# A change to a kernel

A Trainium2 kernel in raw Bass. Each change is traced through the code before it is run; then its result is given, and at the end why.

## The inputs

From the reference program:

~~~python
D_MODEL = 1024
BATCH = 1
SEQ = 256
DEPTH = 1
CHUNK = 64
D_CONV = 3 * D_MODEL // 4
CONV_WIDTH = 31
D_SSM = D_MODEL // 4
SSM_GROUP = 16
N_SSM_GROUPS = D_SSM // SSM_GROUP
SSM_STATE = 64
D_IN = 2 * D_CONV + D_SSM + 2 * D_MODEL
N_EXPERTS = 32
TOP_K = 4
D_FF_EXPERT = D_MODEL
SWIGLU_LIMIT = 7.0
SWIGLU_ALPHA = 1.702
MOE_BLOCK = 256
NORM_EPS = 1e-6
kernel_name = "hybrid_conformer_s5_moe_block"
_drawn_inputs = setup_inputs
def setup_inputs(seed: int = 0) -> dict:
    key = jax.random.key(seed)
    ks = jax.random.split(key, 32)
    f32 = jnp.float32
    L, D, G, P, H = DEPTH, D_MODEL, N_SSM_GROUPS, SSM_STATE, SSM_GROUP
    E, F = N_EXPERTS, D_FF_EXPERT
    def nrm(k, shape, scale):
        return jax.random.normal(k, shape, f32) * scale
    log_step = jax.random.uniform(ks[9], (L, G), f32, math.log(1e-3), math.log(1e-1))
    a_re = -0.5 + nrm(ks[7], (L, G, P), 0.01)
    a_im = math.pi * jnp.arange(P, dtype=f32)[None, None, :] + nrm(ks[8], (L, G, P), 0.01)
    return {
        "x": nrm(ks[0], (BATCH, SEQ, D), 1.0),
        "norm_mix_g": 1.0 + nrm(ks[1], (L, D), 0.05),
        "w_in": nrm(ks[2], (L, D, D_IN), D ** -0.5),
        "conv_w": nrm(ks[3], (L, CONV_WIDTH, D_CONV), CONV_WIDTH ** -0.5),
        "conv_b": nrm(ks[4], (L, D_CONV), 0.02),
        "conv_ln_g": 1.0 + nrm(ks[5], (L, D_CONV), 0.05),
        "conv_ln_b": nrm(ks[6], (L, D_CONV), 0.02),
        "w_conv_out": nrm(ks[10], (L, D_CONV, D), D_CONV ** -0.5),
        "ssm_a_re": a_re,
        "ssm_a_im": a_im,
        "ssm_log_step": log_step,
        "ssm_b_re": nrm(ks[11], (L, G, P, H), (2 * H) ** -0.5),
        "ssm_b_im": nrm(ks[12], (L, G, P, H), (2 * H) ** -0.5),
        "ssm_c_re": nrm(ks[13], (L, G, H, P), (2 * P) ** -0.5),
        "ssm_c_im": nrm(ks[14], (L, G, H, P), (2 * P) ** -0.5),
        "ssm_d": nrm(ks[15], (L, D_SSM), 1.0),
        "w_ssm_glu": nrm(ks[16], (L, D_SSM, D_SSM), D_SSM ** -0.5),
        "b_ssm_glu": nrm(ks[17], (L, D_SSM), 0.02),
        "w_ssm_out": nrm(ks[18], (L, D_SSM, D), D_SSM ** -0.5),
        "w_out": nrm(ks[19], (L, D, D), D ** -0.5),
        "norm_ffn_g": 1.0 + nrm(ks[20], (L, D), 0.05),
        "w_router": nrm(ks[21], (L, D, E), D ** -0.5),
        "b_router": nrm(ks[22], (L, E), 0.01),
        "w_gate_up": nrm(ks[23], (L, E, D, 2 * F), D ** -0.5),
        "b_gate_up": nrm(ks[24], (L, E, 2 * F), 0.02),
        "w_down": nrm(ks[25], (L, E, F, D), F ** -0.5),
        "b_down": nrm(ks[26], (L, E, D), 0.02),
        "norm_final_g": 1.0 + nrm(ks[27], (D,), 0.05),
    }
def setup_inputs(seed=0):
    import zlib
    import numpy as np
    out = dict(_drawn_inputs(seed))
    spreads = {}
    factors = {'conv_ln_b': 2.916,
     'ssm_a_re': 64.0,
     'b_ssm_glu': 7.726,
     'b_gate_up': 5.38,
     'b_down': 6.171,
     'ssm_a_im': 2.75,
     'ssm_b_re': 4.07,
     'ssm_b_im': 5.884,
     'ssm_c_re': 3.614,
     'ssm_c_im': 3.244}
    for name, (base, spread) in spreads.items():
        noise = np.random.default_rng([zlib.crc32(name.encode()), seed]).standard_normal(out[name].shape)
        drawn = base * np.exp(spread * noise) if base else spread * noise
        out[name] = __import__('jax').numpy.asarray(drawn.astype(out[name].dtype))
    for name, factor in factors.items():
        out[name] = (out[name] * factor).astype(out[name].dtype)
    return out
~~~

## The kernel

This version passes the check below. Parts that the changes do not touch are left out, as marked.

~~~python
import itertools
import numpy as np
import concourse.bass as bass
from concourse import mybir
from contextlib import ExitStack
F32 = mybir.dt.float32
BF16 = mybir.dt.bfloat16
I32 = mybir.dt.int32
U32 = mybir.dt.uint32
ALU = mybir.AluOpType
ACT = mybir.ActivationFunctionType
AX = mybir.AxisListType
D = 1024
T = 256
TT = T // 128
KD = D // 128
DC = 768
KC = DC // 128
W = 31
DS = 256
G, P, H = 16, 64, 16
ST = G * P // 128
E = 32
TOPK = 4
FF = 1024
CAP = 64
MORE = T // CAP - 1
EPS = 1e-6
CH = 2048
SLOTS = 24
PER = 12
# ... lines 32 to 36 left out
C2 = float(np.float32(np.round((TWO_PI - C1) * 2 ** 20) / 2 ** 20))
C3 = float(TWO_PI - C1 - C2)
ROUND = 12582912.0
SCAN_TAPS = 8
# ... lines 41 to 47 stand in the diff
AGAIN_STEPS = 6
MORE_STEPS = MORE * BLOCK_STEPS + AGAIN_STEPS
def build(nc, x, norm_mix_g, w_in, conv_w, conv_b, conv_ln_g, conv_ln_b, w_conv_out,
          ssm_a_re, ssm_a_im, ssm_log_step, ssm_b_re, ssm_b_im, ssm_c_re, ssm_c_im, ssm_d,
          w_ssm_glu, b_ssm_glu, w_ssm_out, w_out, norm_ffn_g, w_router, b_router,
          w_gate_up, b_gate_up, w_down, b_down, norm_final_g, out):
    with ExitStack() as ctx:
        def sb(name, shape, dt=F32):
            return ctx.enter_context(nc.sbuf_tensor(name, shape, dt))
        def sem(name):
            return ctx.enter_context(nc.semaphore(name))
        ring = sb("ring", [128, SLOTS * CH])
        def at(slot, n, off=0):
            return ring[:, slot * CH + off:slot * CH + off + n]
        def grid(ap, *dims):
            names = "abcd"[:len(dims)]
            sizes = {c: d for c, d in zip(names[1:], dims[1:])}
            return ap.rearrange(f"p ({' '.join(names)}) -> p {' '.join(names)}", **sizes)
# ... lines 66 to 81 left out
        PADT = T + W - 1
# ... lines 83 to 102 left out
        area = sb("area", [128, 3584])
        hT = grid(area[:, 0:2048], KD, T)
        uT = grid(area[:, 2048:2560], 2, T)
        q_pool = grid(area[:, 2560:3072], 2, T)
        diag = grid(area[:, 2688:2944], TT, 128)
        rstd_all = area[:, 3072:3328]
        sig_a = grid(area[:, 3072:3584], 2, T)
        mean, rstdc = area[:, 3072:3328], area[:, 3328:3584]
# ... lines 111 to 118 stand in the diff
        gate = sb("gate", [128, TT, E + 1])
        pick = sb("pick", [128, TT, CAP])
# ... lines 121 to 128 stand in the diff
        numf = spread[0:1, :, :, :].rearrange("p t d s -> p (t d s)")[:, 0:3 * E + 1]
        late = spread[:, :, :, :].rearrange("p t d s -> p (t d s)")
        par = late[:, 0:54]
        taps = grid(late[:, 54:54 + KC * W], KC, W)
# ... lines 133 to 146 left out
        bank = [ctx.enter_context(nc.psum_tensor(f"bank{i}", [128, 512], F32)) for i in range(8)]
# ... lines 148 to 154 left out
        ss, rstd, ss4 = sm[:, 0:2], sm[:, 2:4], sm[:, 4:8]
        top_sum, neg_top = sm[:, 8:10], sm[:, 10:12]
# ... lines 157 to 166 left out
        wconv_in = sem("wconv_in")
        wssm_in = sem("wssm_in")
        wout_in = sem("wout_in")
        ffn_in = sem("ffn_in")
# ... lines 171 to 177 stand in the diff
        consts = sem("consts")
        params_pe = sem("params_pe")
        params_sb = sem("params_sb")
        x_sq = sem("x_sq")
# ... lines 182 to 243 left out
        gmT_sb = sem("gmT_sb")
        nums_ready = sem("nums_ready")
        biasb_ready = sem("biasb_ready")
        pick_ready = sem("pick_ready")
        h_pe = sem("h_pe")
        h_row = sem("h_row")
        hT_pe = sem("hT_pe")
        h_T = sem("h_T")
        chunk_used = sem("chunk_used")
        g_clip = sem("g_clip")
        g_sig = sem("g_sig")
        act_ready = sem("act_ready")
        spT_pe = sem("spT_pe")
        spT_sb = sem("spT_sb")
        aT_pe = sem("aT_pe")
        a_T = sem("a_T")
        y_row = sem("y_row")
        spread_ready = sem("spread_ready")
        lin_ready = sem("lin_ready")
        swi = sem("swi")
        passed = sem("passed")
        step = sem("step")
        x2_pe = sem("x2_pe")
# ... lines 267 to 273 stand in the diff
        dn_v = w_down[0].rearrange("e (p k) n -> e p k n", p=128)
        @block.sync
        def _(sp):
            for t in range(TT):
# ... lines 278 to 280 left out
            for src, n in ((norm_mix_g, 8), (conv_b, 6), (conv_ln_g, 6), (conv_ln_b, 6), (ssm_d, 2), (b_ssm_glu, 2)):
                sp.dma_start(par_rows[r0:r0 + n, :], src[0].rearrange("(k p) -> k p", p=128)).then_inc(par_in, 16)
                r0 += n
            for src in (ssm_a_re, ssm_a_im):
                sp.dma_start(par_rows[r0:r0 + ST, :], src[0].rearrange("(t g) p -> t (g p)", g=2)).then_inc(par_in, 16)
# ... lines 286 to 294 left out
            for ri, src in enumerate((ssm_b_re, ssm_b_im)):
                sp.dma_start(ssb[:, ri, :, :], src[0].rearrange("(t g) p h -> (g p) t h", g=2)).then_inc(ssm_in, 16)
            for ri, src in enumerate((ssm_c_re, ssm_c_im)):
                sp.dma_start(cld[:, ri, :, :], src[0].rearrange("(c g) h p -> (g h) c p", c=2)).then_inc(c_in, 16)
# ... lines 299 to 309 left out
            def load(e, j, half, n=1, signal=None):
                room = at(half * PER + j, n * CH)
                c = j - KD
                if c < 0:
                    src, dst = gu_v[e, :, j:j + n, :], grid(room, n, CH)
                else:
                    src, dst = dn_v[e, :, 2 * c:2 * c + 2 * n, :], grid(room, 2 * n, D)
                sp.dma_start(dst, src).then_inc(quad_in[(half * PER + j) // 4] if signal is None else signal, 16)
            sp.wait_ge(y_pe, ST)
            sp.dma_start(gffn, norm_ffn_g.to_broadcast([128, D])).then_inc(ffn_in, 16)
# ... lines 320 to 333 left out
            for h in range(2):
                sp.dma_start(bdown[h], b_down[0, :, h * 512:h * 512 + 512]).then_inc(down_in, 16)
# ... lines 336 to 344 left out
            for j in (1, 2, 3, 4):
                sp.wait_ge(wout_used, j)
                load(1, j, 1)
            load(1, 5, 1)
            sp.wait_ge(logits_pe, TT)
            load(1, 6, 1)
            sp.wait_ge(top8, TT)
            load(1, 7, 1)
            sp.wait_ge(gates_ready, TT)
# ... lines 354 to 383 stand in the diff
        def _(pool):
            own = [0]
            def link(ins):
                own[0] += 1
                ins.then_inc(pool_own, 1)
                pool.wait_ge(pool_own, own[0])
            g = nc.gpsimd
            link(g.memset(ident[:, :], 0.0))
# ... lines 392 to 412 left out
            for ri in range(2):
                for ct in range(2):
                    ins = g.tensor_tensor(grid(at(23, 128, (2 * ct + ri) * 128), 2, P),
                                          cld[:, ri, ct, :].unsqueeze(1).to_broadcast([128, 2, P]),
                                          pmask[:, ri, :].unsqueeze(2).to_broadcast([128, 2, P]), ALU.mult)
            ins.then_inc(raw_ready, 1)
# ... lines 419 to 426 left out
            for ri in range(2):
                for ct in range(2):
                    ins = g.tensor_tensor(grid(at(11, 128, (2 * ct + ri) * 128), 4, 2, H),
                                          bbar[:, ri, 4 * ct:4 * ct + 4, :].unsqueeze(2).to_broadcast([128, 4, 2, H]),
                                          hmask.unsqueeze(1).unsqueeze(3).to_broadcast([128, 4, 2, H]), ALU.mult)
            ins.then_inc(raw_ready, 1)
# ... lines 433 to 472 left out
            g.memset(gate[:, :, E:E + 1], 0.0).then_inc(consts, 1)
# ... lines 474 to 478 left out
        def _(act):
# ... lines 480 to 482 left out
            for t in range(TT):
                act.wait_ge(x_in[t], 16)
                s.activation(squares[:, t, :], x_sb[:, t, :], ACT.Square, accum_out=ss[:, t:t + 1]).then_inc(x_sq, 1)
            act.wait_ge(var_x, 1)
            s.activation(rstd, ss, ACT.Sqrt).then_inc(std_x, 1)
            act.wait_ge(params_pe, 1)
            s.activation(par[:, :], bank[7][:, 0:54], ACT.Copy).then_inc(params_sb, 1)
            act.wait_ge(spread_pe, 1)
            s.activation(rstd_all, bank[6][:, 0:T], ACT.Copy).then_inc(rstd_sb, 1)
# ... lines 492 to 505 left out
            def take(n):
                c = ORDER[n]
                src = win_bank(n)[:, :]
                act.wait_ge(win_pe, n + 1)
                if c in (3, 4, 5):
                    if c > 3:
                        act.wait_ge(win_dve, c - 3)
                    s.activation(sig_a, grid(src, 2, T), ACT.Sigmoid).then_inc(win_act, 1)
                elif c == 6:
                    s.activation(uT, grid(src, 2, T), ACT.Copy).then_inc(win_act, 1)
                elif c < 11:
                    s.activation(gateC[:, 2 * (c - 7):2 * (c - 7) + 2, :], grid(src, 2, T), ACT.Sigmoid).then_inc(win_act, 1)
                else:
                    s.activation(gateS[:, 2 * (c - 11):2 * (c - 11) + 2, :], grid(src, 2, T), ACT.Sigmoid).then_inc(win_act, 1)
            def bu_copy(t):
# ... lines 521 to 523 left out
                s.activation(bu[t % 2], grid(bank[t % 2][:, :], 2, T), ACT.Copy).then_inc(bu_sb, 1)
            act.wait_ge(rawT_pe, 1)
            s.activation(cT, grid(bank[0][:, :], 2, 2, 128), ACT.Copy).then_inc(rawT_sb, 1)
            take(2)
            act.wait_ge(rawT_pe, 2)
            s.activation(bT, grid(bank[1][:, :], 2, 2, 128), ACT.Copy).then_inc(rawT_sb, 1)
# ... lines 530 to 544 left out
            for k in range(KC):
                act.wait_ge(centred, k + 1)
                s.activation(silu[:, k, :], conv[:, k, :], ACT.Square).then_inc(conv_sq, 1)
# ... lines 548 to 552 left out
            s.activation(rstdc, rstdc, ACT.Sqrt).then_inc(std_c, 1)
# ... lines 554 to 557 left out
            for t in range(TT):
# ... lines 559 to 562 left out
                for h in (1, 0):
                    if h == 0:
                        act.wait_ge(h_ready, 2 * t + 1)
                    s.activation(area[:, 512 * h:512 * h + 512], bank[2 * t + h][:, :], ACT.Square,
                                 accum_out=ss4[:, 2 * t + h:2 * t + h + 1]).then_inc(x1_sq, 1)
                act.wait_ge(h2T_pe, 2 * t + 1)
                s.activation(h2T[:, t, 0:4, :], grid(bank[4 + 2 * t][:, :], 4, 128), ACT.Copy).then_inc(h2T_act, 1)
                act.wait_ge(var_h, t + 1)
                s.activation(rstd[:, t:t + 1], ss[:, t:t + 1], ACT.Sqrt).then_inc(std_h, 1)
                act.wait_ge(top8, t + 1)
                s.activation(pe4[:, t, :], v8[:, t, 0:TOPK], ACT.Exp, bias=neg_top[:, t:t + 1],
                             accum_out=top_sum[:, t:t + 1]).then_inc(probs, 1)
            def h_row_copy():
# ... lines 576 to 645 stand in the diff
            own = [0]
            def link(ins):
                own[0] += 1
                ins.then_inc(dve_own, 1)
                dve.wait_ge(dve_own, own[0])
            def var_of_sum(n):
                return v.tensor_scalar(ss, ss, 1.0 / n, EPS, ALU.mult, ALU.add)
            dve.wait_ge(x_sq, TT)
            var_of_sum(D).then_inc(var_x, 1)
# ... lines 655 to 657 left out
            for t in range(TT):
                v.tensor_scalar(diag[:, t, :], ident[:, :], rstd[:, t:t + 1], None, ALU.mult).then_inc(diag_ready, 1)
# ... lines 660 to 668 left out
            v.tensor_scalar(kk, kk, -ROUND, None, ALU.add).then_inc(dve_th, 1)
# ... lines 670 to 675 left out
            v.tensor_scalar(ra, ra, -1.0, TWO_PI / 4, ALU.mult, ALU.add).then_inc(dve_rr, 1)
# ... lines 677 to 701 left out
            v.tensor_tensor(bbar[:, 1, :, :], bbar[:, 1, :, :], btmp[:, :, :], ALU.add).then_inc(dve_f, 1)
# ... lines 703 to 709 left out
            def gated_half(m):
# ... lines 711 to 716 left out
                ins = v.tensor_tensor(vT[:, m, W - 1:PADT], sig_a[:, m, :], half_bank[1][m], ALU.mult)
                if m == 0:
                    link(ins)
                else:
                    ins.then_inc(win_dve, 1)
                    dve.wait_ge(win_dve, 1)
            last_tap = {}
            def tap(k, w):
                src, acc = vT[:, k, w:w + T], bank[2][:, k % 2 * T:k % 2 * T + T]
                if w == 0:
                    if k >= 2:
                        dve.wait_ge(conv_done, k - 1)
                    ins = v.tensor_scalar(acc, src, taps[:, k, 0:1], p_cb[:, k:k + 1], ALU.mult, ALU.add)
                else:
                    dve.wait_ge(dve_own, last_tap[k])
                    ins = v.scalar_tensor_tensor(conv[:, k, :] if w == W - 1 else acc, src, taps[:, k, w:w + 1], acc,
                                                 ALU.mult, ALU.add)
                if w == W - 1:
                    ins.then_inc(conv_done, 1)
                else:
                    own[0] += 1
                    last_tap[k] = own[0]
                    ins.then_inc(dve_own, 1)
# ... lines 740 to 758 left out
            for t in range(ST):
# ... lines 760 to 772 left out
                v.tensor_tensor(xs[t % NX][:, 1, :], xs[t % NX][:, 1, :], zz[:, 0, :], ALU.add).then_inc(states, 1)
# ... lines 774 to 789 left out
            v.tensor_scalar(rstdc, bank[1][:, 0:T], 1.0 / DC, EPS, ALU.mult, ALU.add).then_inc(var_c, 1)
# ... lines 791 to 799 left out
            v.tensor_copy(biasb[0:32, :], bias32[0:32, :]).then_inc(biasb_ready, 1)
# ... lines 801 to 806 left out
            for j in range(4):
                dve.wait_ge(conv_pe, j + 1)
                link(v.tensor_tensor(gateC[:, 2 * j:2 * j + 2, :], gateC[:, 2 * j:2 * j + 2, :],
                                     grid(bank[4 + j][:, :], 2, T), ALU.mult))
                v.tensor_tensor(gateC[:, 2 * j:2 * j + 2, :], gateC[:, 2 * j:2 * j + 2, :], gateS[:, 2 * j:2 * j + 2, :],
                                ALU.add).then_inc(mixed, 1)
# ... lines 813 to 824 stand in the diff
                    if h == 1:
                        dve.wait_ge(x1_sq, 2 * t + 1)
                    p, c = slice(h * 64, h * 64 + 64), slice(h * 512, h * 512 + 512)
                    v.tensor_tensor(dst[:, p, :], grid(gffn[:, c], 64, KD), grid(bank[2 * t + h][:, :], 64, KD),
                                    ALU.mult).then_inc(h_ready, 1)
            def gates(t):
                dve.wait_ge(probs, t + 1)
                link(v.reciprocal(top_sum[:, t:t + 1], top_sum[:, t:t + 1]))
# ... lines 833 to 835 left out
                v.tensor_reduce(gate[:, t, 0:E], selv[:, t].rearrange("p k e -> p e k"), AX.X, ALU.add).then_inc(gates_ready, 1)
# ... lines 837 to 839 left out
            for t in range(TT):
# ... lines 841 to 846 left out
                row_var(t).then_inc(var_h, 1)
# ... lines 848 to 854 left out
                v.tensor_scalar(neg_top[:, t:t + 1], v8[:, t, 0:1], -1.0, None, ALU.mult).then_inc(top8, 1)
# ... lines 856 to 859 left out
                v.tensor_reduce(mask[:, t, :], selv[:, t].rearrange("p k e -> p e k"), AX.X, ALU.add).then_inc(mask_ready, 1)
# ... lines 861 to 866 left out
            def picks(e, slot, buf):
                for t in range(TT):
                    v.tensor_scalar(pick[:, t, :], slot, rank[:, t, bass.ds(e, 1)], rstd[:, t:t + 1], ALU.is_equal, ALU.mult)
                return v.tensor_copy(onehot[:, buf, :], esel[:, bass.ds(e, 1)].to_broadcast([96, CAP]))
            def spreads(e, slot):
                both = slot.unsqueeze(1).to_broadcast([128, 2, CAP])
                for t in range(TT):
                    last = v.tensor_scalar(spread[:, t, :, :], both, rank[:, t, bass.ds(e, 1)], gate[:, t, bass.ds(e, 1)],
                                           ALU.is_equal, ALU.mult)
                return last
            def clip_gate():
                return v.tensor_scalar(gc, bank[4][:, :], 7.0, None, ALU.min)
            def clip_lin():
                return v.tensor_scalar(lc, bank[5][:, :], 7.0, -7.0, ALU.min, ALU.max)
            def lin_times_gate():
                return v.scalar_tensor_tensor(lc, lc, 1.0, gc, ALU.add, ALU.mult)
            def times_sigmoid():
                return v.tensor_tensor(gc.rearrange("a (k p) -> a p k", k=KD), grid(lc, 64, KD), grid(sg, 64, KD), ALU.mult)
            first = iota[:, 0:CAP]
            picks(0, first, 0).then_inc(pick_ready, 1)
            gates(1)
            over_f, upto, before_f = numf[:, 0:E], numf[:, E + 1:2 * E + 1], numf[:, 2 * E + 1:3 * E + 1]
            link(v.tensor_scalar(over_f, bank[5][0:1, 2 * E:3 * E], float(CAP), None, ALU.is_gt))
            link(v.tensor_tensor_scan(upto, over_f, over_f, 0.0, ALU.add, ALU.bypass))
            link(v.tensor_tensor(before_f, upto, over_f, ALU.subtract))
            v.tensor_copy(nums[:, 0:E], over_f).then_inc(step, 1)
            v.tensor_copy(nums[:, E:2 * E], before_f)
            v.tensor_copy(nums[:, 2 * E:2 * E + 1], upto[:, E - 1:E]).then_inc(nums_ready, 1)
# ... lines 895 to 943 stand in the diff
            pe.wait_ge(consts, 1)
            for t in range(TT):
                pe.wait_ge(x_in[t], 16)
                for k in range(KD):
                    tr(bank[k // 2][:, (k % 2) * T + t * 128:(k % 2) * T + t * 128 + 128],
                       x_sb[:, t, k * 128:k * 128 + 128], ident[:, :])
            pe.wait_ge(par_in, 16 * 9)
            pe.wait_ge(ls_rows, 1)
            tr(bank[7][:, 0:54], par_rows[:, :], ident[0:54, 0:54]).then_inc(params_pe, 1)
# ... lines 953 to 1127 left out
            mm(bank[5][0:1, 2 * E:3 * E], ones[:, 0:1], mask[:, 1, :], start=False, stop=True).then_inc(cum_pe, 1)
            stay_warm(WARM[3], 4)
            def down_bias(n):
                return mm(bank[n][:, :], gmT[:, n // 2 * 128:n // 2 * 128 + 128], bdown[n % 2],
                          start=False, stop=False, skip_group_check=True)
# ... lines 1133 to 1142 left out
            def act_transposes():
                for k in range(KD):
                    for h in range(2):
                        r, c = slice(64 * h, 64 * h + 64), slice(k * 64, k * 64 + 64)
                        last = mm(bank[4][r, c], gc[r, c], ident[r, r], start=True, stop=True)
                return last
            def spread_transposes():
                for t in range(TT):
# ... lines 1151 to 1160 stand in the diff
                for b in range(2):
                    for h in range(2):
                        mm(bank[4 + b][64 * h:64 * h + 64, :], onehot[:, buf, :], biasb[:, (2 * b + h) * 512:(2 * b + h + 1) * 512],
                           start=True, stop=False)
                for k in range(KD):
                    if uses is not None:
                        arrived(half, k, uses)
                    w = at(half * PER + k, CH)
                    for b in range(2):
                        for h in range(2):
                            last = mm(bank[4 + b][64 * h:64 * h + 64, :], heT[:, k % 4, k // 4 * 64:k // 4 * 64 + 64],
                                      w[:, b * FF + h * 512:b * FF + h * 512 + 512], start=False, stop=(k == KD - 1))
# ... lines 1173 to 1195 stand in the diff
                if not first:
                    pe.wait_ge(spT_sb, e)
                gate_up(half, half, uses)
# ... lines 1199 to 1222 stand in the diff
                            pe.wait_ge(step, o)
                            scatter().then_inc(step, 1)
                            pe.wait_ge(step, o + 2)
                            gather().then_inc(step, 1)
                            pe.wait_ge(step, o + 4)
                            transposes(hrow, 7)
                            spread_transposes().then_inc(step, 1)
                            pe.wait_ge(step, o + 6)
                            gate_up(half, half).then_inc(step, 1)
                            pe.wait_ge(step, o + 11)
                            tr(bank[7][:, 0:128], ident[:, :], ident[:, :])
                            act_transposes().then_inc(step, 1)
                            pe.wait_ge(step, o + 13)
                            down(half).then_inc(step, 1)
                        a = before * MORE_STEPS + MORE * BLOCK_STEPS + 1
                        pe.wait_ge(step, a)
                        scatter().then_inc(step, 1)
                        pe.wait_ge(step, a + 2)
                        gather().then_inc(step, 1)
                        pe.wait_ge(step, a + 4)
                        transposes(hrow, 7).then_inc(step, 1)
                        pe.wait_ge(step, a + 6)
                        pe.sem_inc(passed, 1)
            def loads_of(e, g):
                ends = itertools.accumulate(EARLY[e])
                return sum(1 for n in ends if 4 * g < n <= 4 * g + 4)
            first_loads = 64, 64, 64
            later = [[first_loads[g] + 16 * (loads_of(half, g) + loads_of(half + 2, g) - 2) for g in range(3)] for half in range(2)]
            pe.wait_ge(pick_ready, 1)
# ... lines 1252 to 1258 stand in the diff
            pe.wait_ge(gmT_sb, 1)
# ... lines 1260 to 1285 stand in the diff
                for h in range(2):
                    last = scatter_half(2 * t + h, stop=True)
                last.then_inc(x2_pe, 1)
_INS = ["x", "norm_mix_g", "w_in", "conv_w", "conv_b", "conv_ln_g", "conv_ln_b", "w_conv_out",
# ... lines 1290 to 1302 left out
~~~

## The check

Each version is built for the chip and then run in the instruction-level simulator with its race detector on. The run must end, and the outputs must be finite and agree with the reference within bounds. A version can fail by a data race, a semaphore race, a deadlock, NaN or inf, wrong values, a read of memory that it has not written, or a refusal by the build. The simulator fills memory that was never written with NaN and refuses most reads of bytes that still belong to an earlier tile.

## Change 1, to the kernel above

~~~diff
--- before.py
+++ after.py
@@ -41,7 +41,7 @@
 LEAD = 10
 EARLY = (1, 1, 1, 1, 1, 1, 1, 1, 1, 1, 2), (2, 2, 2, 2, 2, 2), (2, 2, 2, 2, 4), (2, 2, 4, 4)
 MIDDLE = 4, 4, 4
-LAST = 4, 2, 2, 1, 1, 1, 1
+END = {E - 3: (4, 2, 2, 4), E - 2: (4, 2, 1, 1, 1, 1, 1, 1), E - 1: (2, 2, 2, 1, 1, 1, 1, 1, 1)}
 WARM = 8, 2, 6, 3
 LEVELS = 8
 BLOCK_STEPS = 15
@@ -111,8 +111,10 @@
         gc, sg, lc = area[:, 0:512], area[:, 512:1024], area[:, 1024:1536]
         actT = grid(area[:, 1536:2048], KD, 64)
         hrow, yrow = area[:, 2048:2560], area[:, 2560:3072]
-        bdown = area[0:E, 1536:2048], area[0:E, 2560:3072]
         heT = grid(area[:, 3072:3584], 4, 128)
+        act_2 = grid(area[:, 1024:1536], KD, 64)
+        yrow_2 = area[:, 3072:3584]
+        spT_2 = grid(area[:, 2048:2304], TT, 128)
         ident = sb("ident", [128, 128])
         iota = sb("iota", [128, T], BF16)
         rank = sb("rank", [128, TT, E + 1])
@@ -121,8 +123,11 @@
         ones = pick[:, :, :].rearrange("p t s -> p (t s)")
         spread = sb("spread", [128, TT, 2, CAP])
         spT = sb("spT", [128, TT, 128])
-        gmT = spT[0:E, :, :].rearrange("e t p -> e (t p)")
-        biasb = sb("biasb", [96, 4 * 512], BF16)
+        gm_sb = sb("gm_sb", [128, T])
+        gmT = gm_sb[96:128, :]
+        biases = sb("biases", [128, 2 * 512])
+        biasb = biases[0:96, :].bitcast(BF16)
+        bdown = biases[96:128, 0:512], biases[96:128, 512:1024]
         esel = sb("esel", [96, E + 1], BF16)
         onehot = sb("onehot", [96, 2, CAP], BF16)
         nums = sb("nums", [1, 2 * E + 1], I32)
@@ -171,7 +176,7 @@
         down_in = sem("down_in")
         fin_in = sem("fin_in")
         quad_in = [sem(f"quad_in{i}") for i in range(SLOTS // 4)]
-        end_in = [sem(f"end_in{i}") for i in range(len(LAST))]
+        end_in = {e: [sem(f"end{e}_in{i}") for i in range(len(parts))] for e, parts in END.items()}
         stored = sem("stored")
         dve_own = sem("dve_own")
         pool_own = sem("pool_own")
@@ -267,7 +272,10 @@
         x2_sq = sem("x2_sq")
         var_f = sem("var_f")
         std_f = sem("std_f")
-        o_ready = sem("o_ready")
+        by_gain = sem("by_gain")
+        rstd_f = sem("rstd_f")
+        o_dve = sem("o_dve")
+        o_act = sem("o_act")
         block = ctx.enter_context(nc.Block())
         win_v = w_in[0].rearrange("(k p) n -> p k n", p=128)
         gu_v = w_gate_up[0].rearrange("e (p k) n -> e p k n", p=128)
@@ -354,30 +362,47 @@
             load(1, 8, 1)
             sp.wait_ge(nums_ready, 1)
             any_more = sp.value_load(nums[0:1, 2 * E:2 * E + 1], min_val=0, max_val=E)
-            def refill(e, half, parts, signals=None):
+            def more_done(e):
                 with sp.If(any_more > 0):
                     over = sp.value_load(nums[0:1, bass.ds(e, 1)], min_val=0, max_val=1)
                     with sp.If(over > 0):
                         before = sp.value_load(nums[0:1, bass.ds(e + E, 1)], min_val=0, max_val=E)
                         sp.wait_ge(step, before * MORE_STEPS + MORE_STEPS + 1)
                         sp.sem_inc(passed, 1)
+            def refill(e, half, parts):
+                more_done(e)
                 j = 0
-                for p, n in enumerate(parts):
+                for n in parts:
                     sp.wait_ge(chunk_used, e * PER + j + n)
-                    load(e + 2, j, half, n, None if signals is None else signals[p])
+                    load(e + 2, j, half, n)
+                    j += n
+            def refill_end(e, first, last):
+                j = 0
+                for n, signal in zip(END[e], end_in[e]):
+                    if first <= j < last:
+                        sp.wait_ge(chunk_used, (e - 2) * PER + j + n)
+                        load(e, j, e % 2, n, signal)
                     j += n
             for e, parts in enumerate(EARLY):
                 refill(e, e % 2, parts)
-            with sp.Fori(len(EARLY) // 2, E // 2 - 2) as i:
+            with sp.Fori(len(EARLY) // 2, E // 2 - 3) as i:
                 for half in range(2):
                     refill(i * 2 + half, half, MIDDLE)
-            refill(E - 4, 0, MIDDLE)
-            refill(E - 3, 1, LAST, end_in)
-            sp.wait_ge(chunk_used, E * PER - PER)
+            refill(E - 6, 0, MIDDLE)
+            more_done(E - 5)
+            refill_end(E - 3, 0, PER)
+            more_done(E - 4)
+            refill_end(E - 2, 0, KD)
+            more_done(E - 3)
+            refill_end(E - 1, 0, KD)
+            refill_end(E - 2, KD, PER)
+            refill_end(E - 1, KD, PER)
+            sp.wait_ge(chunk_used, (E - 2) * PER + KD)
+            more_done(E - 2)
             sp.dma_start(at(0, D), norm_final_g.unsqueeze(0).to_broadcast([128, D])).then_inc(fin_in, 16)
             for t in range(TT):
                 for h in range(2):
-                    sp.wait_ge(o_ready, 2 * t + h + 1)
+                    sp.wait_ge(o_act if h else o_dve, t + 1)
                     sp.dma_start(out[0, t * 128:t * 128 + 128, h * 512:h * 512 + 512], at(1 + t, 512, h * 512)).then_inc(stored, 16)
             sp.wait_ge(stored, 16 * 2 * TT)
         @block.gpsimd
@@ -576,70 +601,92 @@
                 return s.activation(hrow, bank[6][:, :], ACT.Copy)
             def h_T_copy():
                 return s.activation(heT, grid(bank[7][:, :], 4, 128), ACT.Copy)
-            def a_T_copy():
-                return s.activation(actT, grid(bank[4][:, :], KD, 64), ACT.Copy)
-            def y_row_copy():
-                return s.activation(yrow, bank[6][:, :], ACT.Copy)
+            def a_T_copy(dst=actT):
+                return s.activation(dst, grid(bank[4][:, :], KD, 64), ACT.Copy)
+            def y_row_copy(dst=yrow, b=6):
+                return s.activation(dst, bank[b][:, :], ACT.Copy)
             def sigmoid():
                 return s.activation(sg, gc, ACT.Sigmoid, scale=1.702)
-            def spread_copy():
-                return s.activation(spT[:, :, :], grid(bank[5][:, 0:T], 2, 128), ACT.Copy)
+            def spread_copy(dst=spT):
+                return s.activation(dst[:, :, :], grid(bank[5][:, 0:T], 2, 128), ACT.Copy)
             act.wait_ge(h_pe, 1)
             h_row_copy().then_inc(h_row, 1)
             act.wait_ge(gmT_pe, 1)
-            s.activation(gmT, bank[4][0:E, 0:T], ACT.Copy).then_inc(gmT_sb, 1)
+            s.activation(gmT, bank[4][96:128, 0:T], ACT.Copy).then_inc(gmT_sb, 1)
             act.wait_ge(hT_pe, 1)
             h_T_copy().then_inc(h_T, 1)
             act.wait_ge(nums_ready, 1)
             any_more = act.value_load(nums[0:1, 2 * E:2 * E + 1], min_val=0, max_val=E)
-            with act.Fori(0, E // 2) as i:
+            def activate(e):
+                act.wait_ge(g_clip, e + 1)
+                sigmoid().then_inc(g_sig, 1)
+            def copy_next(e, act_dst=actT, spread_dst=spT):
+                act.wait_ge(h_pe, e + 2)
+                h_row_copy().then_inc(h_row, 1)
+                act.wait_ge(aT_pe, e + 1)
+                a_T_copy(act_dst).then_inc(a_T, 1)
+                act.wait_ge(hT_pe, e + 2)
+                h_T_copy().then_inc(h_T, 1)
+                act.wait_ge(spT_pe, e + 1)
+                spread_copy(spread_dst).then_inc(spT_sb, 1)
+            def more_blocks(e):
+                with act.If(any_more > 0):
+                    over = act.value_load(nums[0:1, bass.ds(e, 1)], min_val=0, max_val=1)
+                    with act.If(over > 0):
+                        before = act.value_load(nums[0:1, bass.ds(e + E, 1)], min_val=0, max_val=E)
+                        with act.Fori(0, MORE) as b:
+                            o = before * MORE_STEPS + b * BLOCK_STEPS + 1
+                            act.wait_ge(step, o + 3)
+                            h_row_copy().then_inc(step, 1)
+                            act.wait_ge(step, o + 5)
+                            h_T_copy()
+                            spread_copy().then_inc(step, 1)
+                            act.wait_ge(step, o + 8)
+                            sigmoid().then_inc(step, 1)
+                            act.wait_ge(step, o + 12)
+                            a_T_copy().then_inc(step, 1)
+                            act.wait_ge(step, o + 14)
+                            y_row_copy().then_inc(step, 1)
+                        a = before * MORE_STEPS + MORE * BLOCK_STEPS + 1
+                        act.wait_ge(step, a + 3)
+                        h_row_copy().then_inc(step, 1)
+                        act.wait_ge(step, a + 5)
+                        h_T_copy().then_inc(step, 1)
+                        act.wait_ge(step, a + 6)
+                        act.sem_inc(passed, 1)
+            with act.Fori(0, E // 2 - 1) as i:
                 for half in range(2):
                     e = i * 2 + half
-                    act.wait_ge(g_clip, e + 1)
-                    sigmoid().then_inc(g_sig, 1)
-                    act.wait_ge(h_pe, e + 2)
-                    h_row_copy().then_inc(h_row, 1)
-                    act.wait_ge(aT_pe, e + 1)
-                    a_T_copy().then_inc(a_T, 1)
-                    act.wait_ge(hT_pe, e + 2)
-                    h_T_copy().then_inc(h_T, 1)
-                    act.wait_ge(spT_pe, e + 1)
-                    spread_copy().then_inc(spT_sb, 1)
+                    activate(e)
+                    copy_next(e)
                     act.wait_ge(chunk_used, e * PER + PER)
                     y_row_copy().then_inc(y_row, 1)
-                    with act.If(any_more > 0):
-                        over = act.value_load(nums[0:1, bass.ds(e, 1)], min_val=0, max_val=1)
-                        with act.If(over > 0):
-                            before = act.value_load(nums[0:1, bass.ds(e + E, 1)], min_val=0, max_val=E)
-                            with act.Fori(0, MORE) as b:
-                                o = before * MORE_STEPS + b * BLOCK_STEPS + 1
-                                act.wait_ge(step, o + 3)
-                                h_row_copy().then_inc(step, 1)
-                                act.wait_ge(step, o + 5)
-                                h_T_copy()
-                                spread_copy().then_inc(step, 1)
-                                act.wait_ge(step, o + 8)
-                                sigmoid().then_inc(step, 1)
-                                act.wait_ge(step, o + 12)
-                                a_T_copy().then_inc(step, 1)
-                                act.wait_ge(step, o + 14)
-                                y_row_copy().then_inc(step, 1)
-                            a = before * MORE_STEPS + MORE * BLOCK_STEPS + 1
-                            act.wait_ge(step, a + 3)
-                            h_row_copy().then_inc(step, 1)
-                            act.wait_ge(step, a + 5)
-                            h_T_copy().then_inc(step, 1)
-                            act.wait_ge(step, a + 6)
-                            act.sem_inc(passed, 1)
-            s.activation(neg_top, ident[:, 0:2], ACT.Sqrt)
+                    more_blocks(e)
+            activate(E - 2)
+            copy_next(E - 2, spread_dst=spT_2)
+            activate(E - 1)
+            act.wait_ge(spT_pe, E)
+            spread_copy().then_inc(spT_sb, 1)
+            act.wait_ge(aT_pe, E)
+            a_T_copy(act_2).then_inc(a_T, 1)
+            act.wait_ge(chunk_used, (E - 2) * PER + KD + PER)
+            y_row_copy(yrow_2).then_inc(y_row, 1)
+            act.wait_ge(chunk_used, E * PER)
+            y_row_copy(b=7).then_inc(y_row, 1)
+            more_blocks(E - 2)
+            more_blocks(E - 1)
             for t in range(TT):
                 act.wait_ge(x2_pe, t + 1)
                 for h in range(2):
-                    last = s.activation(at(4, 512, 512 * (2 * t + h)), bank[2 * t + h][:, :], ACT.Square,
-                                        accum_out=ss4[:, 2 * t + h:2 * t + h + 1])
-                last.then_inc(x2_sq, 1)
+                    if h == 1:
+                        act.wait_ge(by_gain, 2 * t + 1)
+                    s.activation(at(4, 512, 512 * (2 * t + h)), bank[2 * t + h][:, :], ACT.Square,
+                                 accum_out=ss4[:, 2 * t + h:2 * t + h + 1]).then_inc(x2_sq, 1)
+            for t in range(TT):
                 act.wait_ge(var_f, t + 1)
                 s.activation(rstd[:, t:t + 1], ss[:, t:t + 1], ACT.Sqrt).then_inc(std_f, 1)
+                act.wait_ge(rstd_f, t + 1)
+                s.activation(at(1 + t, 512, 512), at(1 + t, 512, 512), ACT.Copy, scale=rstd[:, t:t + 1]).then_inc(o_act, 1)
         @block.vector
         def _(dve):
             v = nc.vector
@@ -813,12 +860,6 @@
             def row_var(t):
                 link(v.tensor_tensor(ss[:, t:t + 1], ss4[:, 2 * t:2 * t + 1], ss4[:, 2 * t + 1:2 * t + 2], ALU.add))
                 return v.tensor_scalar(ss[:, t:t + 1], ss[:, t:t + 1], 1.0 / D, EPS, ALU.mult, ALU.add)
-            def normed(t, dst, g, ready):
-                link(v.reciprocal(rstd[:, t:t + 1], rstd[:, t:t + 1]))
-                for h in range(2):
-                    c = slice(h * 512, h * 512 + 512)
-                    last = v.scalar_tensor_tensor(dst[:, c], bank[2 * t + h][:, :], rstd[:, t:t + 1], g[:, c], ALU.mult, ALU.mult)
-                    last.then_inc(ready, 1)
             def weighed_by_k(t):
                 dst = rows[:, t, :].rearrange("a (k p) -> a p k", p=128)
                 for h in range(2):
@@ -895,49 +936,83 @@
             dve.wait_ge(nums_ready, 1)
             dve.wait_ge(gates_ready, TT)
             any_more = dve.value_load(nums[0:1, 2 * E:2 * E + 1], min_val=0, max_val=E)
-            with dve.Fori(0, E // 2) as i:
+            def pick_next(e, half):
+                dve.wait_ge(h_pe, e + 1)
+                picks(e + 1, first, 1 - half).then_inc(pick_ready, 1)
+            def gate_and_lin(e):
+                clip_gate().then_inc(g_clip, 1)
+                clip_lin().then_inc(lin_ready, 1)
+                spreads(e, first).then_inc(spread_ready, 1)
+                dve.wait_ge(lin_ready, e + 1)
+                lin_times_gate().then_inc(swi, 1)
+                dve.wait_ge(swi, e + 1)
+                dve.wait_ge(g_sig, e + 1)
+                times_sigmoid().then_inc(act_ready, 1)
+            def more_blocks(e, half):
+                with dve.If(any_more > 0):
+                    over = dve.value_load(nums[0:1, bass.ds(e, 1)], min_val=0, max_val=1)
+                    with dve.If(over > 0):
+                        before = dve.value_load(nums[0:1, bass.ds(e + E, 1)], min_val=0, max_val=E)
+                        with dve.Fori(0, MORE) as b:
+                            o = before * MORE_STEPS + b * BLOCK_STEPS + 1
+                            slot = iota[:, bass.ds(b * CAP + CAP, CAP)]
+                            dve.wait_ge(step, o + 1)
+                            picks(e, slot, half)
+                            spreads(e, slot).then_inc(step, 1)
+                            dve.wait_ge(step, o + 7)
+                            clip_lin()
+                            clip_gate().then_inc(step, 1)
+                            dve.wait_ge(step, o + 9)
+                            lin_times_gate().then_inc(step, 1)
+                            dve.wait_ge(step, o + 10)
+                            times_sigmoid().then_inc(step, 1)
+                        a = before * MORE_STEPS + MORE * BLOCK_STEPS + 1
+                        dve.wait_ge(step, a + 1)
+                        v.memset(yrow, 0.0)
+                        picks(e + 1, first, 1 - half).then_inc(step, 1)
+                        dve.wait_ge(step, a + 6)
+                        dve.sem_inc(passed, 1)
+            with dve.Fori(0, E // 2 - 1) as i:
                 for half in range(2):
                     e = i * 2 + half
-                    dve.wait_ge(h_pe, e + 1)
-                    picks(e + 1, first, 1 - half).then_inc(pick_ready, 1)
+                    pick_next(e, half)
                     dve.wait_ge(chunk_used, e * PER + KD)
-                    clip_gate().then_inc(g_clip, 1)
-                    clip_lin().then_inc(lin_ready, 1)
-                    spreads(e, first).then_inc(spread_ready, 1)
-                    dve.wait_ge(lin_ready, e + 1)
-                    lin_times_gate().then_inc(swi, 1)
-                    dve.wait_ge(swi, e + 1)
-                    dve.wait_ge(g_sig, e + 1)
-                    times_sigmoid().then_inc(act_ready, 1)
-                    with dve.If(any_more > 0):
-                        over = dve.value_load(nums[0:1, bass.ds(e, 1)], min_val=0, max_val=1)
-                        with dve.If(over > 0):
-                            before = dve.value_load(nums[0:1, bass.ds(e + E, 1)], min_val=0, max_val=E)
-                            with dve.Fori(0, MORE) as b:
-                                o = before * MORE_STEPS + b * BLOCK_STEPS + 1
-                                slot = iota[:, bass.ds(b * CAP + CAP, CAP)]
-                                dve.wait_ge(step, o + 1)
-                                picks(e, slot, half)
-                                spreads(e, slot).then_inc(step, 1)
-                                dve.wait_ge(step, o + 7)
-                                clip_lin()
-                                clip_gate().then_inc(step, 1)
-                                dve.wait_ge(step, o + 9)
-                                lin_times_gate().then_inc(step, 1)
-                                dve.wait_ge(step, o + 10)
-                                times_sigmoid().then_inc(step, 1)
-                            a = before * MORE_STEPS + MORE * BLOCK_STEPS + 1
-                            dve.wait_ge(step, a + 1)
-                            v.memset(yrow, 0.0)
-                            picks(e + 1, first, 1 - half).then_inc(step, 1)
-                            dve.wait_ge(step, a + 6)
-                            dve.sem_inc(passed, 1)
+                    gate_and_lin(e)
+                    more_blocks(e, half)
+            pick_next(E - 2, 0)
+            dve.wait_ge(chunk_used, (E - 2) * PER + KD)
+            gate_and_lin(E - 2)
+            dve.wait_ge(chunk_used, (E - 2) * PER + 2 * KD)
+            gate_and_lin(E - 1)
+            more_blocks(E - 2, 0)
+            more_blocks(E - 1, 1)
+            def times_gain(t):
+                for h in (1, 0):
+                    if h == 0:
+                        dve.wait_ge(x2_sq, 2 * t + 1)
+                    v.tensor_tensor(at(1 + t, 512, 512 * h), bank[2 * t + h][:, :], at(0, 512, 512 * h), ALU.mult)                        .then_inc(by_gain, 1)
+            def var_of_halves(t):
+                a, b = ss4[:, 2 * t:2 * t + 1], ss4[:, 2 * t + 1:2 * t + 2]
+                dve.wait_ge(x2_sq, 2 * t + 1)
+                link(v.tensor_scalar(a, a, 1.0 / D, EPS, ALU.mult, ALU.add))
+                dve.wait_ge(x2_sq, 2 * t + 2)
+                v.tensor_scalar(ss[:, t:t + 1], b, 1.0 / D, a, ALU.mult, ALU.add).then_inc(var_f, 1)
+            def scaled_out(t):
+                dve.wait_ge(std_f, t + 1)
+                v.reciprocal(rstd[:, t:t + 1], rstd[:, t:t + 1]).then_inc(rstd_f, 1)
+                dve.wait_ge(rstd_f, t + 1)
+                v.tensor_scalar(at(1 + t, 512), at(1 + t, 512), rstd[:, t:t + 1], None, ALU.mult).then_inc(o_dve, 1)
             dve.wait_ge(fin_in, 16)
-            for t in range(TT):
-                dve.wait_ge(x2_sq, t + 1)
-                row_var(t).then_inc(var_f, 1)
-                dve.wait_ge(std_f, t + 1)
-                normed(t, at(1 + t, D), at(0, D), o_ready)
+            dve.wait_ge(x2_pe, 1)
+            times_gain(0)
+            var_of_halves(0)
+            dve.wait_ge(x2_pe, 2)
+            times_gain(1)
+            dve.wait_ge(by_gain, 2)
+            scaled_out(0)
+            var_of_halves(1)
+            dve.wait_ge(by_gain, 4)
+            scaled_out(1)
         @block.tensor
         def _(pe):
             mm, tr = nc.tensor.matmul, nc.tensor.transpose
@@ -1151,10 +1226,10 @@
                     last = tr(bank[5][:, t * 128:t * 128 + 128], spread[:, t, :, :].rearrange("p a b -> p (a b)"), ident[:, :])
                 return last
             def arrived(half, j, uses):
-                if uses is LAST:
-                    starts = [sum(LAST[:p]) for p in range(len(LAST))]
+                if isinstance(uses, int):
+                    starts = [0, *itertools.accumulate(END[uses])]
                     if j in starts:
-                        pe.wait_ge(end_in[starts.index(j)], 16)
+                        pe.wait_ge(end_in[uses][starts.index(j)], 16)
                 elif j % 4 == 0:
                     pe.wait_ge(quad_in[half * 3 + j // 4], uses[j // 4])
             def gate_up(half, buf, uses=None):
@@ -1173,23 +1248,23 @@
                     if uses is not None:
                         last.then_inc(chunk_used, 1)
                 return last
-            def down(half, uses=None):
-                for k in range(KD):
+            def down(half, uses=None, ks=range(KD), src=actT, b=6):
+                for k in ks:
                     if uses is not None and k % 2 == 0:
                         arrived(half, KD + k // 2, uses)
                     w = grid(at(half * PER + KD + k // 2, CH), 2, D)
                     for h in range(2):
-                        last = mm(bank[6][64 * h:64 * h + 64, :], actT[:, k, :],
+                        last = mm(bank[b][64 * h:64 * h + 64, :], src[:, k, :],
                                   w[:, k % 2, h * 512:h * 512 + 512], start=(k == 0), stop=(k == KD - 1))
                     if uses is not None and k % 2:
                         last.then_inc(chunk_used, 1)
                 return last
-            def scatter_half(n, stop=False):
+            def scatter_half(n, stop=False, by=spT, y=yrow):
                 r = slice(n % 2 * 64, n % 2 * 64 + 64)
-                return mm(bank[n][:, :], spT[r, n // 2, :], yrow[r, :], start=False, stop=stop, skip_group_check=True)
-            def scatter():
+                return mm(bank[n][:, :], by[r, n // 2, :], y[r, :], start=False, stop=stop, skip_group_check=True)
+            def scatter(by=spT, y=yrow):
                 for n in range(4):
-                    last = scatter_half(n)
+                    last = scatter_half(n, by=by, y=y)
                 return last
             def gates_up(e, half, uses, first=False):
                 pe.wait_ge(h_T, e + 1)
@@ -1199,24 +1274,28 @@
             def fetch_next(e):
                 pe.wait_ge(pick_ready, e + 2)
                 gather().then_inc(h_pe, 1)
-            def downs(e, half, uses):
+            def turn_act(e):
                 pe.wait_ge(spread_ready, e + 1)
                 pe.wait_ge(act_ready, e + 1)
                 spread_transposes().then_inc(spT_pe, 1)
                 act_transposes().then_inc(aT_pe, 1)
+            def turn_next(e):
                 pe.wait_ge(h_row, e + 2)
                 transposes(hrow, 7).then_inc(hT_pe, 1)
+            def downs(e, half, uses):
+                turn_act(e)
+                turn_next(e)
                 pe.wait_ge(a_T, e + 1)
                 down(half, uses)
             def add_last(e):
                 pe.wait_ge(y_row, e)
                 scatter()
-            def more_blocks(e, half):
+            def more_blocks(e, half, ys):
                 with pe.If(any_more > 0):
                     over = pe.value_load(nums[0:1, bass.ds(e, 1)], min_val=0, max_val=1)
                     with pe.If(over > 0):
                         before = pe.value_load(nums[0:1, bass.ds(e + E, 1)], min_val=0, max_val=E)
-                        pe.wait_ge(y_row, e + 1)
+                        pe.wait_ge(y_row, ys)
                         pe.sem_inc(passed, 1)
                         with pe.Fori(0, MORE) as b:
                             o = before * MORE_STEPS + b * BLOCK_STEPS + 1
@@ -1252,7 +1331,7 @@
             gather().then_inc(h_pe, 1)
             pe.wait_ge(gates_ready, TT)
             for t in range(TT):
-                last = tr(bank[4][0:E, t * 128:t * 128 + 128], gate[:, t, 0:E], ident[:, :])
+                last = mm(bank[4][96:128, t * 128:t * 128 + 128], gate[:, t, 0:E], ident[:, :], start=True, stop=True)
             last.then_inc(gmT_pe, 1)
             pe.wait_ge(h_row, 1)
             transposes(hrow, 7).then_inc(hT_pe, 1)
@@ -1260,26 +1339,43 @@
             pe.wait_ge(nums_ready, 1)
             gates_up(0, 0, first_loads, first=True)
             any_more = pe.value_load(nums[0:1, 2 * E:2 * E + 1], min_val=0, max_val=E)
-            pe.wait_ge(down_in, 32)
-            for n in range(4):
-                down_bias(n)
             fetch_next(0)
             downs(0, 0, first_loads)
-            more_blocks(0, 0)
+            more_blocks(0, 0, 1)
             def expert(e, half, uses):
                 gates_up(e, half, uses)
                 add_last(e)
                 fetch_next(e)
                 downs(e, half, uses)
-                more_blocks(e, half)
+                more_blocks(e, half, e + 1)
             expert(1, 1, first_loads)
             for e in range(2, len(EARLY)):
                 expert(e, e % 2, [first_loads[g] + 16 * loads_of(e - 2, g) for g in range(3)])
-            with pe.Fori(len(EARLY) // 2, E // 2 - 1) as i:
+            pe.wait_ge(down_in, 32)
+            for n in range(4):
+                down_bias(n)
+            with pe.Fori(len(EARLY) // 2, E // 2 - 2) as i:
                 for half in range(2):
                     expert(i * 2 + half, half, [i * 16 + n for n in later[half]])
-            for half in range(2):
-                expert(E - 2 + half, half, LAST if half else [(E // 2 - 1) * 16 + n for n in later[half]])
+            expert(E - 4, 0, [(E // 2 - 2) * 16 + n for n in later[0]])
+            expert(E - 3, 1, E - 3)
+            gates_up(E - 2, 0, E - 2)
+            add_last(E - 2)
+            fetch_next(E - 2)
+            turn_act(E - 2)
+            turn_next(E - 2)
+            pe.wait_ge(a_T, E - 1)
+            gates_up(E - 1, 1, E - 1)
+            down(0, E - 2, range(4))
+            turn_act(E - 1)
+            down(0, E - 2, range(4, KD))
+            pe.wait_ge(a_T, E)
+            down(1, E - 1, range(4), act_2, 7)
+            pe.wait_ge(y_row, E - 1)
+            scatter(spT_2, yrow_2)
+            down(1, E - 1, range(4, KD), act_2, 7)
+            more_blocks(E - 2, 0, E)
+            more_blocks(E - 1, 1, E)
             pe.wait_ge(y_row, E)
             pe.wait_ge(spT_sb, E)
             for t in range(TT):
~~~

### Trace

1. Hunks.
- `LAST` becomes `END` for experts 29, 30, 31; each tuple sums to 12.
- `bdown` leaves `area`; new aliases `act_2` = area 1024:1536 (`lc`), `yrow_2` = 3072:3584 (`heT`), `spT_2` = 2048:2304 (`hrow`).
- `gmT` moves to `gm_sb[96:128]`; `biases` holds `biasb` (partitions 0:96) and `bdown` (96:128).
- `end_in` per expert; `o_ready` replaced by `by_gain`, `rstd_f`, `o_dve`, `o_act`.
- SP: `more_done`, `refill_end`, new tail, earlier gain DMA into `at(0, D)`.
- ACT: `gmT` from `bank[4][96:128]`; loop to expert 29; tail; split final norm; dummy Sqrt removed.
- DVE: `normed` removed; loop to 29; tail; `times_gain`, `var_of_halves`, `scaled_out`.
- PE: `arrived`, `down`, `scatter` parametrised; `gmT` by `mm`; `down_bias` moved; interleaved tail using banks 6, 7.

2. Loop coverage. SP: EARLY refills 0..3; `Fori(2, 13)` gives 4..25; `refill(26)` loads expert 28; `refill_end` loads 29, 30, 31. PE: `Fori(2, 14)` gives experts 4..27, then 28 with `14*16 + later[0]`, the loop formula at i=14, then 29. ACT and DVE loops cover 0..29. Each expert appears once.

3. `chunk_used` in the PE tail. After expert 29 it is 360. Gate-up 30 gives 368, gate-up 31 gives 376, `down(0, 30, range(4))` 378, its rest 380, `down(1, 31, ...)` 382 then 384. DVE waits 368 and `(E-2)*PER + 2*KD` = 376. ACT waits `360+8+12` = 380 (bank 6 complete) and 384 (bank 7 complete). All match.

4. Refill waits. Expert 29 waits 324+{4,6,8,12}; expert 30 waits 336+j+n up to 348; expert 31 waits 348+j+n up to 360. These refer to experts 27..29, whose counts are unchanged. Starts for END[30] are 0,4,6,7,8,9,10,11, and for END[31] 0,2,4,6,...,11; `arrived` meets each at j=k or j=8+k//2. Is there a cycle, with `more_done(29)` ahead of expert 30's down loads? PE runs `more_blocks(29)` before `gates_up(30)`, needing only resident weights. No cycle.

5. Overwriting weights that extra blocks need. Expert 30's down loads overwrite slots 8..11 of expert 28, after `more_done(E - 4)`. Expert 31's come after `more_done(E - 3)`. The gain DMA into slot 0 waits for 368 and `more_done(E - 2)`, whose `step` value needs PE's `more_blocks(30)` finished. `times_gain` writes slots 1, 2 after `x2_pe`, later than every gate-up. Closed.

6. `spT_2` over `hrow`. ACT's `copy_next(30)` writes `hrow`, waits `hT_pe` 32 (PE's transposes of `hrow` done), then writes `spT_2`. The reader `scatter(spT_2, yrow_2)` waits `y_row` 31, which ACT raises later in its FIFO queue. The next `hrow` write is in `more_blocks`, behind `step` values that PE raises after that scatter. Closed.

7. Banks 4 and 5 before `gates_up(31)`. ACT reads bank 4 in `a_T_copy` for 30: `pe.wait_ge(a_T, E - 1)` is the new line that covers it. It reads bank 5 in `spread_copy`: `pe.wait_ge(spT_sb, e)` with e=31 covers it. `h_T` 32 covers `heT`.

8. `gate_and_lin(31)` without `pick_next`. `clip_gate` overwrites `gc`, read by `act_transposes` 30, and `spreads` overwrites `spread`, read by `spread_transposes` 30. Both PE reads precede gate-up 31, whose last matmul raises 376. The Trainium skill, page "TensorE: Matmul & The Clock Gate", states that matmuls complete in program order. `sg` is rewritten after `g_clip` 32, which follows 376, which follows `act_ready` 31. `onehot` buffer 1 was written by `picks(31)` in `pick_next(30, 0)`.

9. `turn_act(31)` writes banks 5 and 4 after `act_ready` 32, so the clips have read them. ACT writes `spT` after `spT_pe` 32; the last `spT` reader, `add_last(30)`, is earlier on PE. `act_2` over `lc`: written after `aT_pe` 32, after `times_sigmoid` read `lc`. `actT` stays intact for `down(0, 30, range(4, KD))`.

10. Open groups. Bank 6's group is split around `turn_act(31)`, which touches only banks 4, 5. Its start needs ACT's `y_row_copy` 29 done: `add_last(30)` waited `y_row` 30. Bank 7's group is split around a scatter into banks 0..3. Its previous reader `h_T_copy` is covered by `h_T` 32. `yrow_2` over `heT` is written after 380, after gate-up 31. `yrow` is written after 384, after `add_last(30)`.

11. Deferred extra blocks. `more_blocks(30)` on PE waits `y_row` 32, then its first `scatter()` adds `spT`, `yrow` of expert 31. Each block is scattered by the next, the last by the AGAIN scatter, then `yrow` is zeroed. Expert 31's first scatter and the final scatter then add zeros. Expert 31 is counted once. `picks(31, first, 1)` is redone by `picks(31, slot, 1)` in each block. If only 31 overflows, the same holds. `lc` and `heT` are rewritten only after `step` chains that follow `y_row` 32.

12. `gmT` at partitions 96:128. `mm` has lhsT `gate[:, t, 0:E]` [128,32], rhs `ident`, out 32 partitions from 96: the product is the transpose. The same TensorE page says tile positions follow the operands' start partitions at 0/32/64/96. `down_bias` takes `gmT` and `bdown`, both starting at 96, K=32, so the row position agrees. `biasb` as bf16 is [96, 2048], the old shape. Its writers are partly left out.

13. Moved `down_bias`. It has `start=False` into banks 0..3, whose bits were set by the earlier residual sums, so order of adds is irrelevant. New neighbours: before it `down` of expert 3 (bank 6); after it gate-up, then `scatter` into banks 0..3 from row tiles 0 and 64. The Trainium skill, page "PSUM — Partial Sum Buffer", warns that different row tiles must not write one bank at once. Between lie the 36 gate-up matmuls, the full-array ones using all row groups, plus waits on `h_T` and `y_row`. Does a semaphore order them? `add_last(4)` waits `y_row` 4, raised before `down_bias` may finish, so only PE program order separates them.

14. Final norm banks. t=0: ACT reads bank 0 while DVE reads bank 1. ACT's bank 1 read waits `by_gain` 1; DVE's bank 0 read waits `x2_sq` 1. For t=1 the values are 3 and 3, banks 3 and 2. Both wait `x2_pe` t+1. No shared bank.

15. Final norm deadlock and data. ACT squares all four, needing `by_gain` 3 from the first half of `times_gain(1)`, which needs `x2_pe` 2 and `var_of_halves(0)` (`x2_sq` 2). Then Sqrt 0 on `var_f` 1, `rstd_f` 1, scale, Sqrt 1 on `var_f` 2. DVE supplies each in turn. ACT's scale reads the h=1 half, whose `by_gain` it waited. DVE's scale waits `by_gain` 2 and 4. Value: a/D+EPS+b/D, correct. The Square scratch for t=1, h=1 spans slot 4 columns 1536:2048, free.

16. Space. `gm_sb` adds 1 KiB; `biases` equals the old 4 KiB. The ring takes 192 KiB and `area` 14 KiB; other sizes are left out, so no total can be formed. A refusal is possible but not shown.

17. Weighing. No printed line gives a certain fault. The riskiest new accesses are gate-up 31 over banks 4 and 5, closed by `pe.wait_ge(a_T, E - 1)` and `pe.wait_ge(spT_sb, e)`. Remaining risks are the extra 1 KiB and partition-96 operands at build. The version is expected to pass.

Verdict before the run: it passes the check (chance of passing: 66 in 100).

### Result

The version passed the check.

## Why change 1 passed

A near version failed with a data race:

~~~text
PsumBankConflict: PSUM bank conflict (core 0): Activation READ(bank0) and the earlier DVE READ(bank0) both use PSUM bank 0, partitions 0-31, and nothing orders them: the earlier instruction is DVE instruction #647 and engine Activation is only synchronized with DVE instructions through #646.
Prior Instruction I-2669 : DVE TensorTensor wait:S[x2_pe]>=1 out=[dt.float32@ring_set+2048:[[49152, 128], [1, 512]]] in=[dt.float32@bank0_set:[[512, 128], [1, 512]], dt.float32@ring_set:[[49152, 128], [1, 512]]] op=AluOpType.mult 
[cut]
~~~

From that version to this one:

~~~diff
--- before.py
+++ after.py
@@ -679,4 +679,6 @@
                 act.wait_ge(x2_pe, t + 1)
                 for h in range(2):
+                    if h == 1:
+                        act.wait_ge(by_gain, 2 * t + 1)
                     s.activation(at(4, 512, 512 * (2 * t + h)), bank[2 * t + h][:, :], ACT.Square,
                                  accum_out=ss4[:, 2 * t + h:2 * t + h + 1]).then_inc(x2_sq, 1)
@@ -986,7 +988,8 @@
             more_blocks(E - 1, 1)
             def times_gain(t):
-                for h in range(2):
-                    ins = v.tensor_tensor(at(1 + t, 512, 512 * h), bank[2 * t + h][:, :], at(0, 512, 512 * h), ALU.mult)
-                ins.then_inc(by_gain, 1)
+                for h in (1, 0):
+                    if h == 0:
+                        dve.wait_ge(x2_sq, 2 * t + 1)
+                    v.tensor_tensor(at(1 + t, 512, 512 * h), bank[2 * t + h][:, :], at(0, 512, 512 * h), ALU.mult)                        .then_inc(by_gain, 1)
             def var_of_halves(t):
                 a, b = ss4[:, 2 * t:2 * t + 1], ss4[:, 2 * t + 1:2 * t + 2]
@@ -1006,8 +1009,8 @@
             dve.wait_ge(x2_pe, 2)
             times_gain(1)
-            dve.wait_ge(by_gain, 1)
+            dve.wait_ge(by_gain, 2)
             scaled_out(0)
             var_of_halves(1)
-            dve.wait_ge(by_gain, 2)
+            dve.wait_ge(by_gain, 4)
             scaled_out(1)
         @block.tensor
~~~

The near version broke in the split final norm, where ScalarE and VectorE both read banks 0 to 3 once `x2_pe` is raised. The rule comes from the Trainium skill, page "PSUM — Partial Sum Buffer": two engines on one bank and quadrant at once collide, reads against reads included. The message applies the same rule.

In the near version `times_gain` ran `for h in range(2)`, so VectorE read bank 0 behind `x2_pe` alone (I-2669, `wait:S[x2_pe]>=1`). ScalarE's Square for t=0, h=0 read bank 0 behind the same wait, and nothing ordered the two.

Here the engines cross over. VectorE starts at h=1 while ScalarE starts at h=0. `dve.wait_ge(x2_sq, 2 * t + 1)` holds VectorE off bank 2t until ScalarE has read it. `act.wait_ge(by_gain, 2 * t + 1)` holds ScalarE off bank 2t+1 until VectorE has read it. The values are 1 for t=0 and 3 for t=1. `by_gain` now counts per half, hence the waits of 2 and 4 before `scaled_out`.

In the kernel before the change, `normed` read these banks only after `dve.wait_ge(x2_sq, t + 1)`, which followed both Squares. The pass is a simulator result; a chip run is not run.

The trace in hindsight. Step 14 decided it: it paired both new waits with banks 0 to 3, at values 1 and 3. Step 13 says "the 36 gate-up matmuls, the full-array ones using all row groups": the count 4 + 32 = 36 is right, but each matmul writes 64 partitions, so none is full-array; the 32 with 128 contraction rows span all row groups. Step 10 names `y_row_copy` 29 as the read that bank 6's group must follow, but the last read of bank 6 before it is `h_row_copy` in `copy_next(E - 2, ...)`, covered by `pe.wait_ge(h_row, e + 2)` in `turn_next(E - 2)`, value 32. Step 17 ranked banks 4 and 5 as riskiest, while the near version broke on bank 0. The result settles the doubts on the extra 1 KiB and the partition-96 operands. Steps 12, 13 (bits "set by the earlier residual sums") and 16 rested on left-out lines.

To carry over. When a change lets ScalarE and VectorE both read the same PSUM banks behind one producer semaphore, list the bank each touches at each step and check that a wait orders every same-bank pair, reads included. Recount later waits when an increment moves from once per tile to once per half.
